# A change to a kernel

A Trainium2 kernel in Tile. Each change is traced through the code before it is run; then its result is given, and at the end why.

## The inputs

From the reference program:

~~~python
D_MODEL = 1024
BATCH = 1
SEQ = 1024
DEPTH = 1
DEC_BATCH = 8
DEC_SEQ = 1
PAST_LEN = 4096
PAGE_SIZE = 128
DILATED_PATTERNS = ((128, 1), (512, 4), (2048, 16))
N_GROUPS = 3
HEADS_PER_GROUP = 4
HEAD_DIM = 64
ATTN_WIDTH = N_GROUPS * HEADS_PER_GROUP * HEAD_DIM
ATTN_OUT_WIDTH = HEADS_PER_GROUP * HEAD_DIM
ATTN_BLOCK = 128
ATTN_SCALE = HEAD_DIM ** -0.5
ROPE_DIM = HEAD_DIM // 4
ROPE_THETA = 500000.0
RET_HEADS = 4
RET_QK_DIM = 128
RET_V_DIM = 256
RET_QK_WIDTH = RET_HEADS * RET_QK_DIM
RET_V_WIDTH = RET_HEADS * RET_V_DIM
RET_CHUNK = 128
RET_ROPE_THETA = 10000.0
IN_WIDTH = 3 * ATTN_WIDTH + 2 * RET_QK_WIDTH + 2 * RET_V_WIDTH + 2 * D_MODEL
D_FF = ((-(-8 * D_MODEL // 3)) + 255) // 256 * 256
DEEPNORM_ALPHA = (2 * DEPTH) ** 0.25
DEEPNORM_BETA = (8 * DEPTH) ** -0.25
LN_EPS = 1e-5
GN_EPS = 1e-6
kernel_name = 'hybrid_dilated_retention_decoder_step'
_drawn_inputs = setup_inputs
def setup_inputs(seed: int = 0) -> dict:
    key = jax.random.key(seed)
    ks = iter(jax.random.split(key, 40))
    D = D_MODEL
    fan = D ** -0.5
    beta = DEEPNORM_BETA
    def nrm(shape, scale=1.0):
        return jax.random.normal(next(ks), shape, jnp.float32) * scale
    inputs = {}
    inputs['x_prompt'] = nrm((BATCH, SEQ, D))
    inputs['x_sample'] = nrm((DEC_BATCH, DEC_SEQ, D))
    for window, _ in DILATED_PATTERNS:
        L = min(window, PAST_LEN)
        inputs['cache_k_w%d' % window] = nrm((DEPTH, DEC_BATCH, L, HEADS_PER_GROUP, HEAD_DIM))
        inputs['cache_v_w%d' % window] = nrm((DEPTH, DEC_BATCH, L, HEADS_PER_GROUP, HEAD_DIM))
    inputs['state_retention'] = nrm((DEPTH, DEC_BATCH, RET_HEADS, RET_QK_DIM, RET_V_DIM), 0.1)
    inputs['c_prompt'] = nrm((BATCH, D))
    inputs['c_sample'] = nrm((DEC_BATCH, D))
    inputs['w_ada'] = nrm((DEPTH, D, 6 * D), 0.5 * fan)
    inputs['b_ada'] = nrm((DEPTH, 6 * D), 0.02)
    inputs['w_in'] = jnp.concatenate([
        nrm((DEPTH, D, ATTN_WIDTH), fan),
        nrm((DEPTH, D, ATTN_WIDTH), fan),
        nrm((DEPTH, D, ATTN_WIDTH), beta * fan),
        nrm((DEPTH, D, RET_QK_WIDTH), fan),
        nrm((DEPTH, D, RET_QK_WIDTH), fan),
        nrm((DEPTH, D, RET_V_WIDTH), beta * fan),
        nrm((DEPTH, D, RET_V_WIDTH), fan),
        nrm((DEPTH, D, 2 * D), fan),
    ], axis=-1)
    inputs['w_att_out'] = nrm((DEPTH, ATTN_OUT_WIDTH, D), beta * ATTN_OUT_WIDTH ** -0.5)
    inputs['w_ret_out'] = nrm((DEPTH, RET_V_WIDTH, D), beta * RET_V_WIDTH ** -0.5)
    inputs['w_o'] = nrm((DEPTH, D, D), beta * fan)
    inputs['ln1_g'] = 1.0 + nrm((DEPTH, D), 0.02)
    inputs['ln1_b'] = nrm((DEPTH, D), 0.02)
    inputs['w_ffn_in'] = nrm((DEPTH, D, 2 * D_FF), beta * fan)
    inputs['w_ffn_out'] = nrm((DEPTH, D_FF, D), beta * D_FF ** -0.5)
    inputs['ln2_g'] = 1.0 + nrm((DEPTH, D), 0.02)
    inputs['ln2_b'] = nrm((DEPTH, D), 0.02)
    return inputs
def setup_inputs(seed=0):
    import zlib
    import numpy as np
    out = dict(_drawn_inputs(seed))
    spreads = {}
    factors = {'w_att_out': 8.0, 'ln1_g': 21.507, 'ln1_b': 21.182, 'ln2_g': 20.312, 'ln2_b': 21.816}
    for name, (base, spread) in spreads.items():
        noise = np.random.default_rng([zlib.crc32(name.encode()), seed]).standard_normal(out[name].shape)
        drawn = base * np.exp(spread * noise) if base else spread * noise
        out[name] = __import__('jax').numpy.asarray(drawn.astype(out[name].dtype))
    for name, factor in factors.items():
        out[name] = (out[name] * factor).astype(out[name].dtype)
    return out
~~~

## The kernel

This version passes the check below. Parts that the changes do not touch are left out, as marked.

~~~python
import math
from collections import deque
from contextlib import ExitStack
import numpy as np
import concourse.bass as bass
import concourse.tile as tile
from concourse import mybir
from concourse._compat import with_exitstack
from concourse.masks import make_identity
F32 = mybir.dt.float32
F32R = mybir.dt.float32r
AF = mybir.ActivationFunctionType
OP = mybir.AluOpType
AX = mybir.AxisListType
PSUM = bass.MemoryType.PSUM
D = 1024
S = 1024
NB = 8
T = S + NB
KC = D // 128
TCH = ((0, 384), (384, 384), (768, 264))
PATTERNS = ((128, 1), (512, 4), (2048, 16))
D_FF = 2816
FFC = D_FF // 128
PORTIONS = (6, 6, 6, 4)
TLAST = ((640, 392), (0, 384), (384, 256))
ALPHA = 2.0 ** 0.25
ATT_SCALE = 0.125
NEG = -1.0e30
C_QA, C_KA, C_VA, C_RQ, C_RK, C_RV, C_RG, C_GA, C_GB = (
    0, 768, 1536, 2304, 2816, 3328, 4352, 5376, 6400)
N_SLOTS = 34
GAMMA = [1.0 - 2.0 ** (-5.0 - h) for h in range(4)]
CC_MASK1, CC_MASK3, CC_CAUSAL, CC_VS, CC_EPS, CC_EB, CC_END = 0, 256, 384, 512, 516, 520, 584
def host_constants():
    pos = np.concatenate([np.arange(S), np.full(NB, 4096)]).astype(np.float32)
    def angles(rot, theta):
        half = rot // 2
        arg = np.float32(-math.log(theta)) * np.arange(half, dtype=np.float32) * np.float32(2.0 / rot)
        inv = np.exp(arg.astype(np.float64)).astype(np.float32)
        ang = (pos[:, None] * inv[None, :]).astype(np.float32).astype(np.float64)
        return np.cos(ang).T.astype(np.float32), np.sin(ang).T.astype(np.float32)
    rope = np.zeros((4, 128, T), np.float32)
    c, s = angles(16, 500000.0)
    rope[0] = 1.0
    for h in range(2):
        b = 64 * h
        rope[0, b:b + 8], rope[0, b + 8:b + 16] = c, c
        rope[1, b:b + 8], rope[1, b + 8:b + 16] = -s, s
    c, s = angles(128, 10000.0)
    rope[2, :64], rope[2, 64:] = c, c
    rope[3, :64], rope[3, 64:] = -s, s
    cc = np.zeros((128, CC_END), np.float32)
    i = np.arange(128)[:, None]
    j = np.arange(256)[None, :]
    dist = i + 128 - j
    cc[:, CC_MASK1:CC_MASK3] = np.where((dist >= 0) & (dist <= 128), 0.0, NEG)
    j = np.arange(128)[None, :]
    cc[:, CC_MASK3:CC_CAUSAL] = np.where((i % 2 == j % 2) & (i >= j), 0.0, NEG)
    cc[:, CC_CAUSAL:CC_VS] = (i <= j)
    lane = np.arange(128, dtype=np.float64)
    for h in range(4):
        cc[:, CC_VS + h] = GAMMA[h] ** (-(lane + 1)) * 128.0 ** -0.5
        cc[:, CC_EPS + h] = 1e-6 * GAMMA[h] ** (-2 * (lane + 1))
    for b in range(NB):
        cc[:, CC_EB + 8 * b + b] = 1.0
    return rope, cc
class Slots:
    def __init__(self):
        self.free_list = deque()
        self.of = {}
        self.n = 0
    def add(self, pool, count, prefix):
        for i in range(count):
            self.free_list.append((pool, f"{prefix}{i}"))
    def alloc(self, shape=(128, T), dtype=F32, name="slot"):
        pool, tag = self.free_list.popleft()
        self.n += 1
        t = pool.tile(list(shape), dtype, tag=tag, name=f"{name}_{self.n}")
        self.of[id(t)] = (pool, tag, t)
        return t
    def free(self, *tiles):
        for t in tiles:
            pool, tag, _ = self.of.pop(id(t))
            self.free_list.append((pool, tag))
@with_exitstack
def tile_hybrid_decoder_step(ctx: ExitStack, tc: tile.TileContext, a, o):
# ... lines 88 to 90 left out
    keep = ctx.enter_context(tc.tile_pool(name="keep", bufs=1))
    slot_pool = ctx.enter_context(tc.tile_pool(name="slots", bufs=1))
    stream = ctx.enter_context(tc.tile_pool(name="stream", bufs=3))
    psum = ctx.enter_context(tc.tile_pool(name="psum", bufs=1, space=PSUM))
    dram = ctx.enter_context(tc.tile_pool(name="scratch", bufs=1, space=bass.MemoryType.DRAM))
    wk_ctx = tc.tile_pool(name="work", bufs=1)
    wk = wk_ctx.__enter__()
    slots = Slots()
    slots.add(slot_pool, N_SLOTS, "s")
    def bank(tag, shape, bufs):
        full = psum.tile([128, 512], F32, tag=tag, name="ps_" + tag, bufs=bufs)
        rows, inner = shape[0], shape[1:]
        n = int(np.prod(inner))
        ap = full[:rows, :n]
        if len(inner) == 2:
            ap = ap.rearrange("p (a b) -> p a b", a=inner[0])
        elif len(inner) == 3:
            ap = ap.rearrange("p (a b c) -> p a b c", a=inner[0], b=inner[1])
        return ap
    def dbank(shape=(128, 512)):
        return bank("d", shape, 3)
    def abank(shape=(128, 512)):
        return bank("a", shape, 2)
    def bbank(shape=(128, 512)):
        return bank("b", shape, 2)
    def obank(shape=(128, 512)):
        return bank("o", shape, 1)
    ident = keep.tile([128, 128], F32, name="ident")
    make_identity(nc, ident)
    modT = keep.tile([128, 48, 9], F32, name="modT")
    bT = keep.tile([128, 48], F32, name="bT")
    cs = keep.tile([128, 8, 41], F32R, name="cs")
    hd = keep.tile([128, 8, 40], F32R, name="hd")
    eps = keep.tile([128, 2], F32, name="eps")
    nc.vector.memset(eps[:, 0:1], 1e-5)
    nc.vector.memset(eps[:, 1:2], 1e-6)
    def split(raw, hi, lo):
        nc.scalar.copy(hi, raw)
        nc.vector.tensor_sub(lo, raw, hi.bitcast(F32))
    rolling = [False]
    copies = []
    tick = keep.tile([1, 1], F32, name="tick")
    def roll(hi):
        if copies and copies[0] is None:
            copies.pop(0)
        elif copies:
            tk = keep.tile([1, 1], F32, tag="tk", name="tk", bufs=8)
            nc.vector.tensor_copy(tk[:], hi[0:1, 0, 0:1].bitcast(F32))
            ins = nc.gpsimd.tensor_copy(tick[:], tk[:])
            with tc.issue_after(ins.ins):
                dma_o.dma_start(*copies.pop(0))
    def wload(src, shape, raw=None):
        if raw is None:
            raw = stream.tile(list(shape), F32, tag="raw", name="w_raw")
        dma_w.dma_start(raw[:], src)
        hi = stream.tile(list(shape), F32R, tag="hi", name="w_hi")
        lo = stream.tile(list(shape), F32R, tag="lo", name="w_lo")
        split(raw[:], hi[:], lo[:])
        if rolling[0]:
            roll(hi)
        return hi, lo
    def wcols(w, c0, nk=8, k0=0):
        return wload(w[128 * k0:128 * (k0 + nk), c0:c0 + 128].rearrange("(k p) c -> p k c", p=128),
                     (128, nk, 128))
    def mm3(ps, w, acts, t0, n, k0=0, first=True, last=True):
        whi, wlo = w
        nk = len(acts)
        for k, (xhi, xlo) in enumerate(acts):
            f, l = first and k == 0, last and k == nk - 1
            nc.tensor.matmul(ps, whi[:, k0 + k, :], xhi[:, t0:t0 + n], start=f, stop=False)
            nc.tensor.matmul(ps, whi[:, k0 + k, :], xlo[:, t0:t0 + n], start=False, stop=False)
            nc.tensor.matmul(ps, wlo[:, k0 + k, :], xhi[:, t0:t0 + n], start=False, stop=l)
    def dense(w, acts, evac, chunks=TCH, k0=0):
        for t0, n in chunks:
            ps = dbank((128, n))
            mm3(ps, w, acts, t0, n, k0)
            evac(t0, n, ps)
    w_ada, w_in = a["w_ada"], a["w_in"]
    def ada_finish(ps, chunks):
# ... lines 170 to 172 left out
        else:
            m1, m2 = [wk.tile([9, n], F32, tag="kk", name="m", bufs=2) for _ in range(2)]
# ... lines 175 to 188 left out
        if n > 256:
            slots.free(m1, m2)
    def ada_mm(ps, k0, whi, wlo):
        for k in range(whi.shape[1]):
            for i, w in enumerate((whi, wlo)):
                nc.tensor.matmul(ps, cs[:, k0 + k, :], w[:, k], start=k0 + k + i == 0,
                                 stop=k0 + k == 7 and i == 1)
    ada_left = list(range(4, 12))
    def ada_step():
        if ada_left:
            cg = ada_left.pop(0)
            ps = dbank((41, 512))
            for k0 in range(0, 8, 2):
                hi, lo = wload(w_ada[128 * k0:128 * k0 + 256, 512 * cg:512 * cg + 512]
                               .rearrange("(k p) c -> p k c", p=128), (128, 2, 512))
                ada_mm(ps, k0, hi, lo)
            ada_finish(ps, range(4 * cg, 4 * cg + 4))
    SHIFT1, SCALE1, GATE1, SHIFT2, SCALE2, GATE2 = range(0, 48, 8)
    cst = wk.tile([128, CC_END], F32, name="cst")
# ... lines 208 to 223 left out
    pb = bbank((128, 48))
# ... lines 225 to 237 left out
    def first_k(k):
        for (whi, wlo), pss in zip(first, first_ps):
            for ps, (t0, n) in zip(pss, TCH):
                xhi, xlo = hT[k]
                nc.tensor.matmul(ps, whi[:, k, :], xhi[:, t0:t0 + n], start=k == 0, stop=False)
                nc.tensor.matmul(ps, whi[:, k, :], xlo[:, t0:t0 + n], start=False, stop=False)
                nc.tensor.matmul(ps, wlo[:, k, :], xhi[:, t0:t0 + n], start=False, stop=k == 7)
    def load_first(p):
        raw = slots.alloc((128, 8, 128), name="wf_raw")
        dma_w.dma_start(raw[:], w_in[:, C_QA + 128 * p:C_QA + 128 * p + 128]
                        .rearrange("(k p) c -> p k c", p=128))
        hi = slots.alloc((128, 8, 128), F32R, name="wf_hi")
        lo = slots.alloc((128, 8, 128), F32R, name="wf_lo")
        split(raw[:], hi[:], lo[:])
        slots.free(raw)
        first.append((hi, lo))
    ada_src = w_ada[:, :2048].rearrange("(k p) (s f) -> p k s f", p=128, s=2)
    for k in range(8):
        ps = obank((41, 256))
        for kh in range(2):
            raw = slots.alloc((128, 4, 2, 128), name="ada_raw")
            hi, lo = [stream.tile([128, 4, 256], F32R, tag=t, name="w_" + t) for t in ("hi", "lo")]
# ... lines 260 to 267 left out
        for half in range(2):
# ... lines 269 to 278 left out
        hi, lo = slots.alloc(dtype=F32R, name="h_hi"), slots.alloc(dtype=F32R, name="h_lo")
# ... lines 280 to 287 left out
    def form_a(c0, tok_ap, out_v, dec_dram, scale=None):
        w = [wload(w_in[512 * kh:512 * kh + 512, c0:c0 + 256].rearrange("(k p) c -> p k c", p=128),
                   (128, 4, 256)) for kh in range(2)]
        for pr in range(4):
# ... lines 292 to 304 left out
        ps = dbank((40, 256))
# ... lines 306 to 309 left out
        dl = wk.tile([NB, 256], F32, tag="kk", name="dl", bufs=2)
# ... lines 311 to 313 left out
    if True:
# ... lines 315 to 318 left out
        dq = dram.tile([3, NB, 768], F32, name="dq")
        dx = dram.tile([3, 36, S], F32, name="dx")
        dw = dram.tile([3, 4, S], F32, name="dw")
# ... lines 322 to 326 left out
        OG = []
        for g, (win, dil) in enumerate(PATTERNS):
            ls = min(dil, 8)
            qk = []
            for c0 in (C_QA, C_KA):
                for p in range(2):
                    dst = slots.alloc(name="qk")
                    def evac(t0, n, ps, dst=dst):
                        sh = wk.tile([128, 384], F32, tag="sh", name="sh", bufs=2)
                        t1 = wk.tile([128, 384], F32, tag="t1", name="t1", bufs=2)
# ... lines 337 to 362 left out
            def tok_ap(x, bi):
                if dil == 1:
                    return x[:, 128 * bi:128 * bi + 128]
                if dil == 4:
                    return x[:, :S].rearrange("p (b i r) -> p b r i", b=2, r=4)[:, bi % 2, bi // 2, :]
                return x[:, :S].rearrange("p (v j) -> p j v", j=8)[:, bi]
            V = [slots.alloc((128, 4, 256), name="V") for _ in range(2)]
            form_a(C_VA + 256 * g, tok_ap, V, dq[2, :, 256 * g:256 * g + 256])
            for n_, src in enumerate((qT, kT)):
# ... lines 372 to 374 left out
                tk = wk.tile([NB, 256], F32, tag="kk", name="tk", bufs=2)
# ... lines 376 to 378 left out
            st = wk.tile([128, 8, 36], F32, tag="st", name="st", bufs=2)
            nc.vector.memset(st[:], 0.0)
            X = slots.alloc((36, S), name="X")
            pst = None
            for bi in range(8):
# ... lines 384 to 391 left out
                mx = wk.tile([128, 4], F32, tag="mx", name="mx", bufs=3)
# ... lines 393 to 398 left out
                for h in range(4):
                    p, hh = h // 2, h % 2
                    t = wk.tile([128, 256], F32, tag="pm", name="pm", bufs=5)
# ... lines 402 to 409 left out
                PT = []
                for q0 in range(0, ntr, 4):
# ... lines 412 to 415 left out
                    t = wk.tile([128, 4, 128], F32, tag="PT", name="PT", bufs=2)
# ... lines 417 to 447 left out
            for bi in blocks:
# ... lines 449 to 451 left out
                kk = wk.tile([128, 256], F32, tag="kk", name="kk", bufs=2)
# ... lines 453 to 462 left out
        NBt = wk.tile([128, 3, 32], F32, name="NBt")
        Lt = wk.tile([128, 3, 32], F32, name="Lt")
        nM = wk.tile([128, 32], F32, name="nM")
# ... lines 466 to 490 left out
    def rstd(dst, var, e):
        nc.scalar.activation(dst, var, AF.Sqrt, bias=e, scale=1.0)
        nc.vector.reciprocal(dst, dst)
    gated = []
    if True:
# ... lines 496 to 498 left out
        for g in range(3):
            L = PATTERNS[g][0]
            for n_, nm in ((1, "k"), (2, "v")):
                src, dst = a["cache_%s%d" % (nm, g)], o["sample_%s%d" % (nm, g)]
                for b in range(NB):
                    d_, s_ = [t.rearrange("l c -> (l c)") for t in (dst[b, :L - 1], src[b, 1:])]
                    if L == 2048:
                        copies.extend([None] * 2)
                    copies.append(tuple(t.rearrange("(p f) -> p f", p=128) for t in (d_, s_)))
                copies.append((dst[:, L - 1, :], dq[n_, :, 256 * g:256 * g + 256]))
        def decode_attention():
            qtok, ktok, vtok = [slots.alloc((NB, 768), name="tok") for _ in range(3)]
            for n_, t in enumerate((qtok, ktok, vtok)):
                dma_o.dma_start(t[:], dq[n_])
            sc = wk.tile([128, 3, NB, 4], F32, name="sc")
# ... lines 514 to 527 left out
            sall = [slots.alloc((NB, 2, 3, 129), name="sall") for _ in range(2)]
            for g in range(3):
# ... lines 530 to 532 left out
                for i in range(2):
                    nc.vector.tensor_copy(sall[i][:, :, g, 0:128], ps[:, 2 * i:2 * i + 2, :])
            pr = slots.alloc((NB, 12, 64), name="qkn")
            nc.vector.tensor_mul(pr[:], qtok[:].rearrange("p (a d) -> p a d", d=64),
                                 ktok[:].rearrange("p (a d) -> p a d", d=64))
            sn = wk.tile([NB, 12], F32, name="sn")
            nc.vector.tensor_reduce(sn[:], pr[:], axis=AX.X, op=OP.add)
            slots.free(pr)
# ... lines 541 to 543 left out
            mx = wk.tile([NB, 4], F32, name="dmx")
            ls_ = wk.tile([NB, 4], F32, name="dl")
# ... lines 546 to 560 left out
            pT = wk.tile([128, 3, NB, 4], F32, name="pT")
            nc.vector.tensor_copy(pT[:], ps.rearrange("p (g h) b -> p g b h", g=3))
            acc = [slots.alloc((128, 16, 64), name="pv") for _ in range(2)]
            for g, (win, dil) in enumerate(PATTERNS):
                for half in range(2):
                    b0 = 4 * half
# ... lines 567 to 575 left out
            ps = abank((NB, 256))
            for b in range(NB):
                nc.tensor.matmul(ps, eb[:, b, :],
                                 acc[b // 4][:, 4 * (b % 4):4 * (b % 4) + 4, :].rearrange("p h d -> p (h d)"),
                                 start=b == 0, stop=b == NB - 1)
            slots.free(*acc)
            vn = slots.alloc((NB, 3, 4, 64), name="vn")
            for i in range(2):
# ... lines 584 to 597 left out
            slots.free(vn, qtok, ktok, vtok, *sall)
        for h in range(4):
# ... lines 600 to 602 left out
            for c0 in (C_RQ, C_RK):
                dst = slots.alloc(name="rqk")
                def evac(t0, n, ps, dst=dst):
                    sw = wk.tile([128, 384], F32, tag="sh", name="sw", bufs=2)
                    t1 = wk.tile([128, 384], F32, tag="t1", name="t1", bufs=2)
                    nc.scalar.copy(sw[0:64, :n], ps[64:128])
                    nc.scalar.copy(sw[64:128, :n], ps[0:64])
                    nc.vector.tensor_mul(t1[:, :n], ps, rc[:, t0:t0 + n])
                    nc.vector.tensor_mul(sw[:, :n], sw[:, :n], rs[:, t0:t0 + n])
                    nc.vector.tensor_add(dst[:, t0:t0 + n], t1[:, :n], sw[:, :n])
                dense(wcols(w_in, c0 + 128 * h), hT, evac)
                qk.append(dst)
                ada_step()
            q, k = qk
            V = [slots.alloc((128, 4, 256), name="rV") for _ in range(2)]
            if h == 3:
                slots.free(rc, rs)
            dv = dram.tile([NB, 256], F32, name=f"dv{h}")
# ... lines 621 to 625 left out
            mv = wk.tile([128, 8, 2], F32, tag="mv", name="mv", bufs=2)
            rt = wk.tile([128, 8], F32, tag="rt", name="rt", bufs=2)
            R = None
            for c in range(8):
# ... lines 630 to 633 left out
                kt = wk.tile([128, 128], F32, tag="kt", name="kt", bufs=2)
# ... lines 635 to 637 left out
                sT = wk.tile([128, 128], F32, tag="sT", name="sT", bufs=2)
# ... lines 639 to 645 left out
                Rn = wk.tile([128, 256], F32, tag="R", name="R", bufs=3)
# ... lines 647 to 650 left out
                R = Rn
                ob = osb[c // 4][:, c % 4, :]
                nc.scalar.copy(ob, po)
                st6 = wk.tile([128, 6], F32, tag="st6", name="st6", bufs=4)
# ... lines 655 to 669 left out
            kd = wk.tile([128, NB], F32, tag="kd", name="kd", bufs=2)
            nc.vector.tensor_scalar(kd[:], k[:, S:T], 128.0 ** -0.5, None, op0=OP.mult)
            qm = wk.tile([128, NB, NB], F32, tag="qm", name="qm", bufs=2)
# ... lines 673 to 692 left out
            st6 = wk.tile([NB, 6], F32, tag="st6d", name="st6d", bufs=2)
            mvd = wk.tile([NB, 2], F32, tag="mvd", name="mvd", bufs=2)
            rd = wk.tile([NB, 1], F32, tag="rd", name="rd", bufs=2)
            od = wk.tile([NB, 256], F32, tag="kk", name="od", bufs=2)
# ... lines 697 to 705 left out
            for kk in range(2):
                def evac(t0, n, ps, g_=gt[kk]):
                    sg = wk.tile([128, 384], F32, tag="t1", name="sg", bufs=2)
                    nc.scalar.activation(sg[:, :n], ps, AF.Silu)
                    nc.vector.tensor_mul(g_[:, t0:t0 + n], g_[:, t0:t0 + n], sg[:, :n])
                dense(wcols(w_in, C_RG + 256 * h + 128 * kk), hT, evac)
                ada_step()
            if h == 0:
                decode_attention()
    wk_ctx.__exit__(None, None, None)
    late = ctx.enter_context(tc.tile_pool(name="late", bufs=1))
    slots.add(late, 6, "e")
    oa = []
    for p in range(2):
        hi, lo = slots.alloc(dtype=F32R, name="oa_hi"), slots.alloc(dtype=F32R, name="oa_lo")
        split(o_att[p][:], hi[:], lo[:])
        slots.free(o_att[p])
        oa.append((hi, lo))
    rolling[0] = True
    A, G = [], []
    for f in range(8):
        A.append(slots.alloc(name="A"))
        def sig(t0, n, ps, dst=A[f]):
            nc.scalar.activation(dst[:, t0:t0 + n], ps, AF.Sigmoid)
        def mul(t0, n, ps, dst=A[f]):
            nc.vector.tensor_mul(dst[:, t0:t0 + n], dst[:, t0:t0 + n], ps)
        dense(wcols(w_in, C_GA + 128 * f), hT, sig)
        dense(wcols(a["w_att_out"], 128 * f, nk=2), oa, mul)
    for hi, lo in oa:
        slots.free(hi, lo)
    for f in range(8):
        G.append(slots.alloc(name="G"))
        def sig(t0, n, ps, dst=G[f]):
            nc.scalar.activation(dst[:, t0:t0 + n], ps, AF.Sigmoid)
        dense(wcols(w_in, C_GB + 128 * f), hT, sig)
    for hi, lo in hT:
        slots.free(hi, lo)
    gs = [(slots.alloc(dtype=F32R, name="g_hi"), slots.alloc(dtype=F32R, name="g_lo")) for _ in range(8)]
    for t0, n in TCH:
# ... lines 745 to 748 left out
    mix = []
    for f in range(8):
        hi, lo = slots.alloc(dtype=F32R, name="m_hi"), slots.alloc(dtype=F32R, name="m_lo")
        def evac(t0, n, ps):
            c = slice(t0, t0 + n)
            nc.vector.tensor_mul(G[f][:, c], G[f][:, c], ps)
            nc.vector.tensor_add(A[f][:, c], A[f][:, c], G[f][:, c])
            split(A[f][:, c], hi[:, c], lo[:, c])
# ... lines 757 to 759 left out
    for hi, lo in gs:
        slots.free(hi, lo)
    lnp = late.tile([128, 2, 8], F32, name="lnp")
# ... lines 763 to 769 left out
    G2 = late.tile([128, 8, 9], F32, name="G2")
    B2 = late.tile([128, 8, 9], F32, name="B2")
# ... lines 772 to 774 left out
    nc.vector.tensor_tensor(B2[:], modT[:, SCALE2:SCALE2 + 8, :], lb, op=OP.mult)
    nc.vector.tensor_add(B2[:], B2[:], modT[:, SHIFT2:SHIFT2 + 8, :])
    lna = late.tile([128, 2, 8], F32, name="lna")
    nc.vector.tensor_scalar(lna[:], lnp[:], ALPHA, None, op0=OP.mult)
    def ln_stats(z, rows):
        st = late.tile([128, 2, 6], F32, tag="bn", name="bn", bufs=2)
        mv = late.tile([128, 2], F32, tag="bnmv", name="bnmv", bufs=2)
        r = late.tile([128, 1], F32, tag="bnr", name="bnr", bufs=2)
        for i in range(2):
            nc.vector.bn_stats(st[:rows, i, :], z[:rows, 512 * i:512 * i + 512])
        nc.vector.bn_aggr(mv[:rows], st[:rows].rearrange("p a b -> p (a b)"))
        rstd(r[:rows], mv[:rows, 1:2], eps[:rows, 0:1])
        return mv, r
    def layer_norm(z, rows):
        mv, r = ln_stats(z, rows)
        nc.vector.tensor_scalar(z[:rows], z[:rows], mv[:rows, 0:1], r[:rows],
                                op0=OP.subtract, op1=OP.mult)
    def blocks(t0, n):
        b = [(t, 128) for t in range(t0, min(t0 + n, S), 128)]
        return b + [(S, NB)] if t0 + n > S else b
    xr = dram.tile([128, 8, T], F32, name="xr")
    rolling[0] = False
    h2 = [(slots.alloc(dtype=F32R, name="h2_hi"), slots.alloc(dtype=F32R, name="h2_lo")) for _ in range(8)]
    for t0, n in TLAST:
        gm = [slots.alloc((128, 2, 512), name="gm") for _ in range(4)]
        m = min(n, S - t0)
        for f in range(8):
            ps = dbank((128, n))
            mm3(ps, wcols(a["w_o"], 128 * f), mix, t0, n)
# ... lines 804 to 808 left out
        for tb, rows in blks:
# ... lines 810 to 822 left out
            xa = slots.alloc((128, 8, rows), name="xa")
            for half in range(2):
                pb = bbank((128, 4, rows))
                for j in range(4):
                    f = 4 * half + j
                    nc.tensor.transpose(pb[:, j, :], x[:rows, 128 * f:128 * f + 128], ident[:rows, :rows])
                for j in range(4):
                    f = 4 * half + j
                    nc.scalar.activation(xa[:, f, :], pb[:, j, :], AF.Identity, bias=lna[:, 1, f:f + 1],
                                         scale=lna[:, 0, f:f + 1])
                tm = late.tile([128, 4, 128], F32, tag="tm", name="tm", bufs=2)
                c4 = slice(4 * half, 4 * half + 4)
                if tb < S:
                    for j in range(4):
                        f = 4 * half + j
                        nc.vector.tensor_scalar(tm[:, j, :], pb[:, j, :], G2[:, f, 8:9], B2[:, f, 8:9],
                                                op0=OP.mult, op1=OP.add)
                else:
                    nc.vector.tensor_mul(tm[:, :, :NB], pb, G2[:, c4, 0:NB])
                    nc.vector.tensor_add(tm[:, :, :NB], tm[:, :, :NB], B2[:, c4, 0:NB])
                for j in range(4):
                    f = 4 * half + j
                    split(tm[:, j, :rows], h2[f][0][:, tb:tb + rows], h2[f][1][:, tb:tb + rows])
            dma_o.dma_start(xr[:, :, tb:tb + rows], xa[:])
            slots.free(x, xa)
    for hi, lo in mix:
        slots.free(hi, lo)
    rolling[0] = True
    acc = []
    for f in range(8):
        t = slots.alloc(name="acc")
        dma_o.dma_start(t[:], xr[:, f, :])
        acc.append(t)
    def add_out(f, t0, n, ps):
        m = min(n, S - t0)
        c = acc[f][:, t0:t0 + m]
        nc.vector.scalar_tensor_tensor(c, ps[:, :m], modT[:, GATE2 + f, 8:9], c, op0=OP.mult, op1=OP.add)
        if n > m:
            t8 = late.tile([128, NB], F32, tag="t8", name="t8", bufs=2)
            nc.vector.tensor_mul(t8[:], ps[:, m:n], modT[:, GATE2 + f, 0:NB])
            nc.vector.tensor_add(acc[f][:, S:T], acc[f][:, S:T], t8[:])
    w_fi, w_fo = a["w_ffn_in"], a["w_ffn_out"]
    f0 = 0
    for pi, np_ in enumerate(PORTIONS):
        last = pi == len(PORTIONS) - 1
        ff = []
        for f in range(f0, f0 + np_):
            wg = wcols(w_fi, 128 * f)
            wu = wcols(w_fi, D_FF + 128 * f)
            hi, lo = slots.alloc(dtype=F32R, name="ff_hi"), slots.alloc(dtype=F32R, name="ff_lo")
            for t0, n in TLAST:
                pg = dbank((128, n))
                mm3(pg, wg, h2, t0, n)
                tm = late.tile([128, 512], F32, tag="tm", name="tm", bufs=2)
# ... lines 877 to 880 left out
                split(tm[:, :n], hi[:, t0:t0 + n], lo[:, t0:t0 + n])
            ff.append((hi, lo))
        if not last:
            for f in range(8):
                dense(wcols(w_fo, 128 * f, nk=np_, k0=f0), ff, lambda t0, n, ps: add_out(f, t0, n, ps))
# ... lines 886 to 888 left out
    f0 -= np_
    for hi, lo in h2:
        slots.free(hi, lo)
    wres = []
    for fp in range(4):
        raw = stream.tile([128, np_, 256], F32, tag="raw", name="w_raw")
        dma_w.dma_start(raw[:], w_fo[128 * f0:128 * (f0 + np_), 256 * fp:256 * fp + 256]
                        .rearrange("(k p) c -> p k c", p=128))
        hi = slots.alloc((128, np_, 256), F32R, name="wr_hi")
        lo = slots.alloc((128, np_, 256), F32R, name="wr_lo")
        split(raw[:], hi[:], lo[:])
        wres.append((hi, lo))
    lngb = [slots.alloc((128, D), name="ln2") for _ in range(2)]
    for t, nm in zip(lngb, ("ln2_g", "ln2_b")):
        dma_o.dma_start(t[:], a[nm].unsqueeze(0).to_broadcast([128, D]))
    for t0, n in TLAST:
        ys = [(slots.alloc((128, D), name="y"), tb, rows) for tb, rows in blocks(t0, n)]
        for half in range(2):
# ... lines 907 to 911 left out
            for y, tb, rows in ys:
# ... lines 913 to 915 left out
                nc.scalar.copy(y[:rows, 512 * half:512 * half + 512], pz)
        for y, tb, rows in ys:
            mv, r = ln_stats(y, rows)
            nc.vector.scalar_tensor_tensor(y[:rows], y[:rows], mv[:rows, 0:1], lngb[0][:rows],
                                           op0=OP.subtract, op1=OP.mult)
            nc.vector.scalar_tensor_tensor(y[:rows], y[:rows], r[:rows], lngb[1][:rows],
                                           op0=OP.mult, op1=OP.add)
            dma_o.dma_start(o["y_prompt"][tb:tb + rows] if tb < S else o["y_sample"], y[:rows])
            slots.free(y)
OUTPUTS = ([("y_prompt", (S, D)), ("y_sample", (NB, D))]
# ... lines 926 to 939 left out
    for g, (w, _) in enumerate(PATTERNS):
# ... lines 941 to 946 left out
def kernel(**inputs):
# ... lines 948 to 952 left out
    a = {n: nc.dram_tensor(n, v.shape, F32, kind="ExternalInput").ap() for n, v in d.items()}
    o = {n: nc.dram_tensor(n, s, F32, kind="ExternalOutput").ap() for n, s in OUTPUTS}
# ... lines 955 to 959 left out
        for g, (w, _) in enumerate(PATTERNS):
# ... lines 961 to 966 left out
~~~

## The check

Each version is built for the chip and then run in the instruction-level simulator with its race detector on. The run must end, and the outputs must be finite and agree with the reference within bounds. A version can fail by a data race, a semaphore race, a deadlock, NaN or inf, wrong values, a read of memory that it has not written, or a refusal by the build. The simulator fills memory that was never written with NaN and refuses most reads of bytes that still belong to an earlier tile. Tile gives a tile its slot at its first write; tiles of one tag take their slots in the order in which the code first writes them, while other ready work may be reordered; a deadlock over slots is found when the kernel is built.

## Change 1, to the kernel above

~~~diff
--- before.py
+++ after.py
@@ -30,6 +30,7 @@
 C_QA, C_KA, C_VA, C_RQ, C_RK, C_RV, C_RG, C_GA, C_GB = (
     0, 768, 1536, 2304, 2816, 3328, 4352, 5376, 6400)
 N_SLOTS = 34
+DEC = ((0, 1), (0, 1))
 GAMMA = [1.0 - 2.0 ** (-5.0 - h) for h in range(4)]
 CC_MASK1, CC_MASK3, CC_CAUSAL, CC_VS, CC_EPS, CC_EB, CC_END = 0, 256, 384, 512, 516, 520, 584
 def host_constants():
@@ -124,9 +125,9 @@
     eps = keep.tile([128, 2], F32, name="eps")
     nc.vector.memset(eps[:, 0:1], 1e-5)
     nc.vector.memset(eps[:, 1:2], 1e-6)
-    def split(raw, hi, lo):
+    def split(raw, hi, lo, eng=nc.vector):
         nc.scalar.copy(hi, raw)
-        nc.vector.tensor_sub(lo, raw, hi.bitcast(F32))
+        eng.tensor_sub(lo, raw, hi.bitcast(F32))
     rolling = [False]
     copies = []
     tick = keep.tile([1, 1], F32, name="tick")
@@ -139,19 +140,18 @@
             ins = nc.gpsimd.tensor_copy(tick[:], tk[:])
             with tc.issue_after(ins.ins):
                 dma_o.dma_start(*copies.pop(0))
-    def wload(src, shape, raw=None):
-        if raw is None:
-            raw = stream.tile(list(shape), F32, tag="raw", name="w_raw")
+    def wload(src, shape, eng=nc.vector):
+        raw = stream.tile(list(shape), F32, tag="raw", name="w_raw")
         dma_w.dma_start(raw[:], src)
         hi = stream.tile(list(shape), F32R, tag="hi", name="w_hi")
         lo = stream.tile(list(shape), F32R, tag="lo", name="w_lo")
-        split(raw[:], hi[:], lo[:])
+        split(raw[:], hi[:], lo[:], eng)
         if rolling[0]:
             roll(hi)
         return hi, lo
-    def wcols(w, c0, nk=8, k0=0):
+    def wcols(w, c0, nk=8, k0=0, eng=nc.vector):
         return wload(w[128 * k0:128 * (k0 + nk), c0:c0 + 128].rearrange("(k p) c -> p k c", p=128),
-                     (128, nk, 128))
+                     (128, nk, 128), eng)
     def mm3(ps, w, acts, t0, n, k0=0, first=True, last=True):
         whi, wlo = w
         nk = len(acts)
@@ -507,9 +507,6 @@
                     copies.append(tuple(t.rearrange("(p f) -> p f", p=128) for t in (d_, s_)))
                 copies.append((dst[:, L - 1, :], dq[n_, :, 256 * g:256 * g + 256]))
         def decode_attention():
-            qtok, ktok, vtok = [slots.alloc((NB, 768), name="tok") for _ in range(3)]
-            for n_, t in enumerate((qtok, ktok, vtok)):
-                dma_o.dma_start(t[:], dq[n_])
             sc = wk.tile([128, 3, NB, 4], F32, name="sc")
             for g, (win, dil) in enumerate(PATTERNS):
                 for half in range(2):
@@ -525,6 +522,10 @@
                                             kt[:].rearrange("p b (h d) -> p (b h) d", h=4),
                                             axis=AX.X, op=OP.add)
                     slots.free(kt, qb)
+            yield
+            qtok, ktok = [slots.alloc((NB, 768), name="tok") for _ in range(2)]
+            for n_, t in enumerate((qtok, ktok)):
+                dma_o.dma_start(t[:], dq[n_])
             sall = [slots.alloc((NB, 2, 3, 129), name="sall") for _ in range(2)]
             for g in range(3):
                 ps = bbank((NB, 4, 128))
@@ -532,12 +533,10 @@
                     nc.tensor.transpose(ps[:, h, :], sc[:, g, :, h], ident[:])
                 for i in range(2):
                     nc.vector.tensor_copy(sall[i][:, :, g, 0:128], ps[:, 2 * i:2 * i + 2, :])
-            pr = slots.alloc((NB, 12, 64), name="qkn")
-            nc.vector.tensor_mul(pr[:], qtok[:].rearrange("p (a d) -> p a d", d=64),
-                                 ktok[:].rearrange("p (a d) -> p a d", d=64))
+            nc.vector.tensor_mul(qtok[:], qtok[:], ktok[:])
             sn = wk.tile([NB, 12], F32, name="sn")
-            nc.vector.tensor_reduce(sn[:], pr[:], axis=AX.X, op=OP.add)
-            slots.free(pr)
+            nc.vector.tensor_reduce(sn[:], qtok[:].rearrange("p (a d) -> p a d", d=64), axis=AX.X, op=OP.add)
+            slots.free(qtok, ktok)
             for i in range(2):
                 nc.vector.tensor_copy(sall[i][:, :, :, 128],
                                       sn[:].rearrange("p (g h) -> p h g", g=3)[:, 2 * i:2 * i + 2])
@@ -560,6 +559,7 @@
                     nc.tensor.transpose(ps[:, 4 * g + h, :], sall[h // 2][:, h % 2, g, 0:128], ident[:8, :8])
             pT = wk.tile([128, 3, NB, 4], F32, name="pT")
             nc.vector.tensor_copy(pT[:], ps.rearrange("p (g h) b -> p g b h", g=3))
+            yield
             acc = [slots.alloc((128, 16, 64), name="pv") for _ in range(2)]
             for g, (win, dil) in enumerate(PATTERNS):
                 for half in range(2):
@@ -573,13 +573,15 @@
                     if g:
                         nc.vector.tensor_add(acc[half][:], acc[half][:], vt[:])
                         slots.free(vt)
+            yield
             ps = abank((NB, 256))
             for b in range(NB):
                 nc.tensor.matmul(ps, eb[:, b, :],
                                  acc[b // 4][:, 4 * (b % 4):4 * (b % 4) + 4, :].rearrange("p h d -> p (h d)"),
                                  start=b == 0, stop=b == NB - 1)
             slots.free(*acc)
-            vn = slots.alloc((NB, 3, 4, 64), name="vn")
+            vtok, vn = slots.alloc((NB, 768), name="vtok"), slots.alloc((NB, 3, 4, 64), name="vn")
+            dma_o.dma_start(vtok[:], dq[2])
             for i in range(2):
                 nc.vector.tensor_copy(sn[:].rearrange("p (g h) -> p h g", g=3)[:, 2 * i:2 * i + 2],
                                       sall[i][:, :, :, 128])
@@ -595,7 +597,9 @@
                 nc.tensor.transpose(pt[:, p, :], od[:, 0, 128 * p:128 * p + 128], ident[:8, :8])
             for p in range(2):
                 nc.vector.tensor_copy(o_att[p][:, S:T], pt[:, p, :])
-            slots.free(vn, qtok, ktok, vtok, *sall)
+            slots.free(vn, vtok, *sall)
+            yield
+        decode = decode_attention()
         for h in range(4):
             gam = GAMMA[h]
             gC = gam ** 128
@@ -612,8 +616,9 @@
                     nc.vector.tensor_add(dst[:, t0:t0 + n], t1[:, :n], sw[:, :n])
                 dense(wcols(w_in, c0 + 128 * h), hT, evac)
                 qk.append(dst)
-                ada_step()
             q, k = qk
+            if h in DEC[0]:
+                next(decode)
             V = [slots.alloc((128, 4, 256), name="rV") for _ in range(2)]
             if h == 3:
                 slots.free(rc, rs)
@@ -709,9 +714,10 @@
                     nc.scalar.activation(sg[:, :n], ps, AF.Silu)
                     nc.vector.tensor_mul(g_[:, t0:t0 + n], g_[:, t0:t0 + n], sg[:, :n])
                 dense(wcols(w_in, C_RG + 256 * h + 128 * kk), hT, evac)
-                ada_step()
-            if h == 0:
-                decode_attention()
+                if h >= 2:
+                    ada_step()
+            if h in DEC[1]:
+                next(decode)
     wk_ctx.__exit__(None, None, None)
     late = ctx.enter_context(tc.tile_pool(name="late", bufs=1))
     slots.add(late, 6, "e")
@@ -721,7 +727,6 @@
         split(o_att[p][:], hi[:], lo[:])
         slots.free(o_att[p])
         oa.append((hi, lo))
-    rolling[0] = True
     A, G = [], []
     for f in range(8):
         A.append(slots.alloc(name="A"))
@@ -731,6 +736,9 @@
             nc.vector.tensor_mul(dst[:, t0:t0 + n], dst[:, t0:t0 + n], ps)
         dense(wcols(w_in, C_GA + 128 * f), hT, sig)
         dense(wcols(a["w_att_out"], 128 * f, nk=2), oa, mul)
+        if f % 2:
+            ada_step()
+    rolling[0] = True
     for hi, lo in oa:
         slots.free(hi, lo)
     for f in range(8):
@@ -774,17 +782,17 @@
     nc.vector.tensor_tensor(G2[:], modT[:, SCALE2:SCALE2 + 8, :], lg, op=OP.mult)
     nc.vector.tensor_tensor(B2[:], modT[:, SCALE2:SCALE2 + 8, :], lb, op=OP.mult)
     nc.vector.tensor_add(B2[:], B2[:], modT[:, SHIFT2:SHIFT2 + 8, :])
-    lna = late.tile([128, 2, 8], F32, name="lna")
-    nc.vector.tensor_scalar(lna[:], lnp[:], ALPHA, None, op0=OP.mult)
-    def ln_stats(z, rows):
-        st = late.tile([128, 2, 6], F32, tag="bn", name="bn", bufs=2)
+    def ln_aggr(st, rows):
         mv = late.tile([128, 2], F32, tag="bnmv", name="bnmv", bufs=2)
         r = late.tile([128, 1], F32, tag="bnr", name="bnr", bufs=2)
-        for i in range(2):
-            nc.vector.bn_stats(st[:rows, i, :], z[:rows, 512 * i:512 * i + 512])
         nc.vector.bn_aggr(mv[:rows], st[:rows].rearrange("p a b -> p (a b)"))
         rstd(r[:rows], mv[:rows, 1:2], eps[:rows, 0:1])
         return mv, r
+    def ln_stats(z, rows):
+        st = late.tile([128, 2, 6], F32, tag="bn", name="bn", bufs=2)
+        for i in range(2):
+            nc.vector.bn_stats(st[:rows, i, :], z[:rows, 512 * i:512 * i + 512])
+        return ln_aggr(st, rows)
     def layer_norm(z, rows):
         mv, r = ln_stats(z, rows)
         nc.vector.tensor_scalar(z[:rows], z[:rows], mv[:rows, 0:1], r[:rows],
@@ -792,7 +800,8 @@
     def blocks(t0, n):
         b = [(t, 128) for t in range(t0, min(t0 + n, S), 128)]
         return b + [(S, NB)] if t0 + n > S else b
-    xr = dram.tile([128, 8, T], F32, name="xr")
+    xr = dram.tile([T, D], F32, name="xr")
+    xo = dram.tile([T, D], F32, name="xo")
     rolling[0] = False
     h2 = [(slots.alloc(dtype=F32R, name="h2_hi"), slots.alloc(dtype=F32R, name="h2_lo")) for _ in range(8)]
     for t0, n in TLAST:
@@ -800,7 +809,7 @@
         m = min(n, S - t0)
         for f in range(8):
             ps = dbank((128, n))
-            mm3(ps, wcols(a["w_o"], 128 * f), mix, t0, n)
+            mm3(ps, wcols(a["w_o"], 128 * f, eng=nc.gpsimd), mix, t0, n)
             dst = gm[f // 2][:, f % 2, :]
             nc.scalar.activation(dst[:, :m], ps[:, :m], AF.Copy, scale=modT[:, GATE1 + f, 8:9])
             if n > m:
@@ -820,53 +829,86 @@
             if tb == blks[-1][0]:
                 slots.free(*gm)
             layer_norm(x, rows)
-            xa = slots.alloc((128, 8, rows), name="xa")
+            dma_o.dma_start(xr[tb:tb + rows], x[:rows])
             for half in range(2):
                 pb = bbank((128, 4, rows))
                 for j in range(4):
                     f = 4 * half + j
                     nc.tensor.transpose(pb[:, j, :], x[:rows, 128 * f:128 * f + 128], ident[:rows, :rows])
-                for j in range(4):
-                    f = 4 * half + j
-                    nc.scalar.activation(xa[:, f, :], pb[:, j, :], AF.Identity, bias=lna[:, 1, f:f + 1],
-                                         scale=lna[:, 0, f:f + 1])
                 tm = late.tile([128, 4, 128], F32, tag="tm", name="tm", bufs=2)
                 c4 = slice(4 * half, 4 * half + 4)
                 if tb < S:
                     for j in range(4):
                         f = 4 * half + j
-                        nc.vector.tensor_scalar(tm[:, j, :], pb[:, j, :], G2[:, f, 8:9], B2[:, f, 8:9],
-                                                op0=OP.mult, op1=OP.add)
+                        if half:
+                            nc.scalar.activation(tm[:, j, :], pb[:, j, :], AF.Identity, bias=B2[:, f, 8:9],
+                                                 scale=G2[:, f, 8:9])
+                        else:
+                            nc.vector.tensor_scalar(tm[:, j, :], pb[:, j, :], G2[:, f, 8:9], B2[:, f, 8:9],
+                                                    op0=OP.mult, op1=OP.add)
                 else:
                     nc.vector.tensor_mul(tm[:, :, :NB], pb, G2[:, c4, 0:NB])
                     nc.vector.tensor_add(tm[:, :, :NB], tm[:, :, :NB], B2[:, c4, 0:NB])
                 for j in range(4):
                     f = 4 * half + j
                     split(tm[:, j, :rows], h2[f][0][:, tb:tb + rows], h2[f][1][:, tb:tb + rows])
-            dma_o.dma_start(xr[:, :, tb:tb + rows], xa[:])
-            slots.free(x, xa)
+            slots.free(x)
     for hi, lo in mix:
         slots.free(hi, lo)
-    rolling[0] = True
-    acc = []
-    for f in range(8):
-        t = slots.alloc(name="acc")
-        dma_o.dma_start(t[:], xr[:, f, :])
-        acc.append(t)
-    def add_out(f, t0, n, ps):
+    acc = [slots.alloc(name="acc") for f in range(8)]
+    def add_out(f, t0, n, ps, fresh=False):
         m = min(n, S - t0)
         c = acc[f][:, t0:t0 + m]
+        if fresh:
+            nc.scalar.activation(c, ps[:, :m], AF.Copy, scale=modT[:, GATE2 + f, 8:9])
+            if n > m:
+                nc.vector.tensor_mul(acc[f][:, S:T], ps[:, m:n], modT[:, GATE2 + f, 0:NB])
+            return
         nc.vector.scalar_tensor_tensor(c, ps[:, :m], modT[:, GATE2 + f, 8:9], c, op0=OP.mult, op1=OP.add)
         if n > m:
             t8 = late.tile([128, NB], F32, tag="t8", name="t8", bufs=2)
             nc.vector.tensor_mul(t8[:], ps[:, m:n], modT[:, GATE2 + f, 0:NB])
             nc.vector.tensor_add(acc[f][:, S:T], acc[f][:, S:T], t8[:])
+    def bcast(names):
+        ts = []
+        for nm in names:
+            t = slots.alloc((128, D), name=nm)
+            dma_o.dma_start(t[:], a[nm].unsqueeze(0).to_broadcast([128, D]))
+            ts.append(t)
+        return ts
+    ln1 = bcast(("ln1_g", "ln1_b"))
+    for t in ln1:
+        nc.gpsimd.tensor_scalar(t[:], t[:], ALPHA, None, op0=OP.mult)
+    res_blocks = blocks(0, T)
+    def residual():
+        if not res_blocks:
+            return
+        tb, rows = res_blocks.pop(0)
+        x = slots.alloc((128, D), name="xres")
+        dma_o.dma_start(x[:rows], xr[tb:tb + rows])
+        for op, t in zip((OP.mult, OP.add), ln1):
+            nc.vector.tensor_tensor(x[:rows], x[:rows], t[:rows], op=op)
+        dma_o.dma_start(xo[tb:tb + rows], x[:rows])
+        slots.free(x)
+        if not res_blocks:
+            slots.free(*ln1)
+    def load_resident(f0, np_):
+        for fp in range(4):
+            raw = stream.tile([128, np_, 256], F32, tag="raw", name="w_raw")
+            dma_w.dma_start(raw[:], w_fo[128 * f0:128 * (f0 + np_), 256 * fp:256 * fp + 256]
+                            .rearrange("(k p) c -> p k c", p=128))
+            hi = slots.alloc((128, np_, 256), F32R, name="wr_hi")
+            lo = slots.alloc((128, np_, 256), F32R, name="wr_lo")
+            split(raw[:], hi[:], lo[:])
+            wres.append((hi, lo))
     w_fi, w_fo = a["w_ffn_in"], a["w_ffn_out"]
+    wres = []
     f0 = 0
     for pi, np_ in enumerate(PORTIONS):
         last = pi == len(PORTIONS) - 1
         ff = []
         for f in range(f0, f0 + np_):
+            rolling[0] = f >= 2
             wg = wcols(w_fi, 128 * f)
             wu = wcols(w_fi, D_FF + 128 * f)
             hi, lo = slots.alloc(dtype=F32R, name="ff_hi"), slots.alloc(dtype=F32R, name="ff_lo")
@@ -880,47 +922,55 @@
                 nc.vector.tensor_mul(tm[:, :n], tm[:, :n], pu)
                 split(tm[:, :n], hi[:, t0:t0 + n], lo[:, t0:t0 + n])
             ff.append((hi, lo))
-        if not last:
+            if pi:
+                residual()
+        if last:
+            load_resident(f0, np_)
+        else:
             for f in range(8):
-                dense(wcols(w_fo, 128 * f, nk=np_, k0=f0), ff, lambda t0, n, ps: add_out(f, t0, n, ps))
+                dense(wcols(w_fo, 128 * f, nk=np_, k0=f0), ff, lambda t0, n, ps: add_out(f, t0, n, ps, pi == 0))
             for hi, lo in ff:
                 slots.free(hi, lo)
         f0 += np_
     f0 -= np_
     for hi, lo in h2:
         slots.free(hi, lo)
-    wres = []
-    for fp in range(4):
-        raw = stream.tile([128, np_, 256], F32, tag="raw", name="w_raw")
-        dma_w.dma_start(raw[:], w_fo[128 * f0:128 * (f0 + np_), 256 * fp:256 * fp + 256]
-                        .rearrange("(k p) c -> p k c", p=128))
-        hi = slots.alloc((128, np_, 256), F32R, name="wr_hi")
-        lo = slots.alloc((128, np_, 256), F32R, name="wr_lo")
-        split(raw[:], hi[:], lo[:])
-        wres.append((hi, lo))
-    lngb = [slots.alloc((128, D), name="ln2") for _ in range(2)]
-    for t, nm in zip(lngb, ("ln2_g", "ln2_b")):
-        dma_o.dma_start(t[:], a[nm].unsqueeze(0).to_broadcast([128, D]))
+    ln2 = bcast(("ln2_g", "ln2_b"))
     for t0, n in TLAST:
-        ys = [(slots.alloc((128, D), name="y"), tb, rows) for tb, rows in blocks(t0, n)]
+        ys = []
+        for tb, rows in blocks(t0, n):
+            y = slots.alloc((128, D), name="y")
+            dma_o.dma_start(y[:rows], xo[tb:tb + rows])
+            st = late.tile([128, 2, 6], F32, tag="bny", name="bny", bufs=5)
+            ys.append((y, st, tb, rows))
         for half in range(2):
             for f in range(4 * half, 4 * half + 4):
                 ps = dbank((128, n))
                 c = slice(128 * (f % 2), 128 * (f % 2) + 128)
                 mm3(ps, (wres[f // 2][0][:, :, c], wres[f // 2][1][:, :, c]), ff, t0, n)
                 add_out(f, t0, n, ps)
-            for y, tb, rows in ys:
+            c = slice(512 * half, 512 * half + 512)
+            for y, st, tb, rows in ys:
                 pz = abank((rows, 512))
                 for j in range(4):
                     nc.tensor.transpose(pz[:, 128 * j:128 * j + 128], acc[4 * half + j][:, tb:tb + rows], ident[:])
-                nc.scalar.copy(y[:rows, 512 * half:512 * half + 512], pz)
-        for y, tb, rows in ys:
-            mv, r = ln_stats(y, rows)
-            nc.vector.scalar_tensor_tensor(y[:rows], y[:rows], mv[:rows, 0:1], lngb[0][:rows],
+                nc.vector.tensor_add(y[:rows, c], y[:rows, c], pz)
+                nc.vector.bn_stats(st[:rows, half, :], y[:rows, c])
+        for y, st, tb, rows in ys:
+            mv, r = ln_aggr(st, rows)
+            nc.vector.scalar_tensor_tensor(y[:rows], y[:rows], mv[:rows, 0:1], ln2[0][:rows],
                                            op0=OP.subtract, op1=OP.mult)
-            nc.vector.scalar_tensor_tensor(y[:rows], y[:rows], r[:rows], lngb[1][:rows],
-                                           op0=OP.mult, op1=OP.add)
-            dma_o.dma_start(o["y_prompt"][tb:tb + rows] if tb < S else o["y_sample"], y[:rows])
+            dst = o["y_prompt"][tb:tb + rows] if tb < S else o["y_sample"]
+            if t0 != TLAST[-1][0]:
+                nc.scalar.activation(y[:rows], y[:rows], AF.Copy, scale=r[:rows])
+                nc.gpsimd.tensor_add(y[:rows], y[:rows], ln2[1][:rows])
+                dma_o.dma_start(dst, y[:rows])
+            else:
+                for half in range(2):
+                    c = slice(512 * half, 512 * half + 512)
+                    nc.vector.scalar_tensor_tensor(y[:rows, c], y[:rows, c], r[:rows], ln2[1][:rows, c],
+                                                   op0=OP.mult, op1=OP.add)
+                    nc.sync.dma_start(dst[:, c], y[:rows, c])
             slots.free(y)
 OUTPUTS = ([("y_prompt", (S, D)), ("y_sample", (NB, D))]
            + [("prompt_%s%d" % (kv, g), (min(w, S), 256)) for g, (w, _) in enumerate(PATTERNS) for kv in "kv"]
~~~

### Trace

1. Hunks in order.
- `DEC = ((0, 1), (0, 1))`: new constant.
- `split`, `wload`, `wcols` gain `eng`; `wload` loses `raw`.
- `decode_attention` becomes a generator with four `yield`s. The `qtok`/`ktok` loads move to stage 2, `pr` is replaced by an in-place product, `vtok` loads in stage 4.
- Head loop: `ada_step()` leaves the q/k loop, runs in the gate loop for `h >= 2`; `next(decode)` twice for h = 0, 1.
- A loop, after `wk_ctx.__exit__`: `ada_step()` on odd `f`; `rolling[0] = True` moves behind it. Touches pool `wk` tag "kk", `slots`, PSUM tag "d", `modT`.
- `lna` removed; `ln_aggr` split out of `ln_stats`.
- `xr` becomes `[T, D]`, `xo` is new; the `w_o` split subtracts on GpSimd.
- `xa` removed; half 1 of `tm` moves to ScalarE.
- `acc` is no longer preloaded; `fresh` path in `add_out`.
- `bcast`, `ln1`, `residual`, `load_resident` are new; `rolling[0] = f >= 2`.
- Final loop: `y` loaded from `xo`, tag "bny" with `bufs=5`, a new epilogue.

2. Generator stages. h=0 runs stage 1 (`sc`) after q/k and stage 2 (`sall`, `pT`) at the end of the head. h=1 runs stage 3 (`acc`) and stage 4 (`o_att[p][:, S:T]`). Four `next` calls meet four `yield`s, so no StopIteration. All four run before `wk_ctx.__exit__`, so `sc`, `sn` and `pT` come from an open pool. No PSUM tile crosses a `yield`: `ps` is copied to `pT` before the second one, and `abank` is taken after the third. `qtok` is freed after its reduce; whether the hidden lines 541 to 560 still name it cannot be seen. `vtok` is loaded from `dq[2]`, which `form_a` received as `dq[2, :, 256 * g:256 * g + 256]` for all three g.

3. Count of `ada_step`. `ada_left` holds cg 4 to 11, eight entries. h=2 and h=3 give two calls each (cg 4 to 7); f = 1, 3, 5, 7 give cg 8 to 11. The total is eight. Chunks 16 to 47 of `modT` are first read in printed code at `G2`/`B2` (`SCALE2` = 32, `SHIFT2` = 24), after f = 7. Any further call in hidden lines finds the list shorter or empty and does no harm.

4. Does `ada_finish` allocate from the closed pool? The last four steps run after `wk_ctx.__exit__(None, None, None)`. The printed `else` branch reads `wk.tile([9, n], F32, tag="kk", ...)`. The function ends with `if n > 256: slots.free(m1, m2)`; `Slots.free` pops `self.of[id(t)]`, so for n > 256 the two tiles must have come from `slots.alloc`. `ada_step` passes `dbank((41, 512))`. The line setting `n` and lines 175 to 188 are left out; the printed free line points the 512-wide case at `slots`, which stays open.

5. Slot count in the A loop: 34 + 6 = 40. Held at f = 7: `hT` 16, `oa` 4, `A` 8, and the retention outputs (`gt`, two per head, 8) = 36. `m1`, `m2` bring 38, which fits. Other hidden holders are not visible. In the head loop there are 34 slots: through h=1, `sall` (2) is held throughout and `acc` (2) from stage 3, beside `hT` 16, `rc`/`rs` 2, `o_att` 2, `gt` 2+2, q/k 2, `V` 2, `osb` 2: 34 if none is freed earlier, with `m1`/`m2` no longer needed there. The frees lie in hidden lines, so the total cannot be formed; this stays open.

6. Slot count in the FFN. Held: `h2` 16, `acc` 8, `ln1` 2 = 26. Portion 0 adds `ff` 12 = 38. Portion 1, f = 11: 38 plus `xres` = 39. `res_blocks = blocks(0, T)` gives eight blocks of 128 and `(1024, 8)`. Calls at f = 6 to 11 take six, f = 12, 13, 14 take three, and `ln1` is freed at f = 14. Last portion: 16 + 8 + `ff` 8 = 32, then `load_resident` allocates 8 more: exactly 40, with `h2` freed only afterwards. `popleft` succeeds with none spare, provided `A`, `G` and `gm` were freed, which the old code also needed for its 36. Final loop: `acc` 8, `ff` 8, `wres` 8, `ln2` 2, `y` up to 4 = 30. A `wr_hi` tile is 4 × 256 × 4 = 4096 bytes, inside the 4128-byte slot.

7. Are all cache copies issued? `copies` per name: g=0 gives 9, g=1 gives 9, g=2 gives 8 × 3 + 1 = 25; for k and v, 86 entries, one popped per rolling `wload`. Rolling loads now: G loop 8; the mix loop (hidden line, eight `w_ret_out` column loads while the flag is still true) 8; FFN f = 2 to 21, two each, 40; `w_fo` 3 × 8 = 24, with the flag true since f = 5, 11, 17 ≥ 2. The sum is 80, six short of 86.

8. Checking step 7 against the old code. Old: A loop 16, G 8, mix 8, FFN 44, `w_fo` 24 = 100 ≥ 86. New: the A loop is outside the window (−16) and f = 0, 1 lose 4, giving 80. The `w_o` loads run under `rolling[0] = False`, and `load_resident` calls `dma_w.dma_start` directly without `roll`. `mix` needs one weight block per f in lines 757 to 759; a doubled count there is not suggested by `dense`, which loads once for three chunks. No printed line drains `copies` at the end; the kernel body closes on `slots.free(y)`, and the diff context of lines 886 to 888 shows only frees and `f0 += np_`.

9. Which entries remain? The order is k0 (1–9), v0 (10–18), k1 (19–27), v1 (28–36), k2 (37–61), v2 (62–86). In v2, batch b occupies 62+3b to 64+3b, the real copy last. Entry 80 is the first `None` of b = 6. Left over: `None`, copy b=6 (82), two `None`, copy b=7 (85), and the last-row copy from `dq` (86). So `sample_v2[6, :2047]`, `sample_v2[7, :2047]` and `sample_v2[:, 2047, :]` are never written. The simulator fills unwritten memory with NaN, and no instruction reads these bytes, so they surface in the output check.

10. Data flow of the residual. `xr[tb:tb + rows]` is written for every block of `TLAST` (640–1023 and the sample rows, 0–383, 384–639). `residual` computes x·(α·g) + α·b for all nine blocks, matching the old `lna` affine. `xo` is complete by f = 14, before the `y` loads. `fresh` is true only for pi = 0, where `TCH` covers all 1032 columns; the last chunk has m = 256, n = 264, so `acc[f][:, S:T]` is written.

11. Legality of new operands. The GpSimd instructions touch `raw`, `hi`, `lo`, `ln1`, `y`, `ln2`, all SBUF; the Trainium skill page "PSUM — Partial Sum Buffer" bars only PSUM for that engine. Whether GpSimd may write an `F32R` output the Trainium skill does not say; a refusal stays possible. `tensor_add(y, y, pz)` has one PSUM input. Tag "bny": 4, 3 and 2 tiles per chunk against five slots, each chunk's released by `ln_aggr` within that chunk, so no cycle forms.

12. Weighing. A build refusal (GpSimd `F32R` output, slots in step 5, hidden lines of `ada_finish`) would come first but is only possible. The shortfall of 80 pops against 86 entries holds on every schedule, and rests on the printed counts plus eight hidden mix loads. The forecast is that the build and run finish and `sample_v2` holds NaN.

Verdict before the run: it produces NaN or inf (chance of passing: 12 in 100).

### Result

The version produced NaN or inf.

~~~text
output 0 (1, 1024, 1024): relative error 1.486e-06 (under 2e-2 is asked for); farthest at (0, 452, 1012): -152.12742614746094 for -152.12823486328125
output 1 (8, 1, 1024): relative error 1.185e-06 (under 2e-2 is asked for); farthest at (6, 0, 997): -57.744239807128906 for -57.744441986083984
output 2 (1, 1, 128, 4, 64): relative error 5.098e-07 (under 2e-2 is asked for); farthest at (0, 0, 6, 0, 26): -2.066349983215332 for -2.0663537979125977
output 3 (1, 1, 128, 4, 64): relative error 5.067e-07 (under 2e-2 is asked for); farthest at (0, 0, 3, 3, 50): -2.0778939723968506 for -2.0778920650482178
output 4 (1, 1, 512, 4, 64): relative error 5.096e-07 (under 2e-2 is asked for); farthest at (0, 0, 63, 1, 27): -1.5660946369171143 for -1.5660984516143799
output 5 (1, 1, 512, 4, 64): relative error 5.109e-07 (under 2e-2 is asked for); farthest at (0, 0, 133, 0, 57): 2.331676483154297 for 2.331678867340088
output 6 (1, 1, 1024, 4, 64): relative error 5.159e-07 (under 2e-2 is asked for); farthest at (0, 0, 17, 0, 55): -3.184156894683838 for -3.184152841567993
output 7 (1, 1, 1024, 4, 64): relative error 5.100e-07 (under 2e-2 is asked for); farthest at (0, 0, 530, 2, 23): -2.035916805267334 for -2.035914421081543
output 8 (1, 1, 4, 128, 256): relative error 3.080e-06 (under 2e-2 is asked for); farthest at (0, 0, 3, 71, 244): 0.43545132875442505 for 0.435389906167984
output 9 (1, 8, 128, 4, 64): relative error 4.831e-08 (under 2e-2 is asked for); farthest at (0, 1, 127, 0, 47): -0.24540182948112488 for -0.24539899826049805
output 10 (1, 8, 128, 4, 64): relative error 2.887e-08 (under 2e-2 is asked for); farthest at (0, 1, 127, 0, 51): -1.0960315465927124 for -1.0960299968719482
output 11 (1, 8, 512, 4, 64): relative error 2.403e-08 (under 2e-2 is asked for); farthest at (0, 5, 511, 1, 63): -2.5871262550354004 for -2.5871291160583496
[cut]
~~~

## Trying a fix

Step 9, with the count of step 7: outputs 0 to 11 agree, and the cut message hides `sample_v2`. A repair must make pops cover entries. Halving the `None` spacers leaves 70 entries for 80 pops, keeping both delayed `rolling` windows; rolling at `f` = 0, 1 gives only 84.

~~~diff
--- before.py
+++ after.py
@@ -504,5 +504,5 @@
                     d_, s_ = [t.rearrange("l c -> (l c)") for t in (dst[b, :L - 1], src[b, 1:])]
                     if L == 2048:
-                        copies.extend([None] * 2)
+                        copies.extend([None])
                     copies.append(tuple(t.rearrange("(p f) -> p f", p=128) for t in (d_, s_)))
                 copies.append((dst[:, L - 1, :], dq[n_, :, 256 * g:256 * g + 256]))
~~~

Four lists of 9 and two of 17 make 70 entries, so the last `dq` row copy of `sample_v2` is popped with ten rolls spare. Even without the eight likely hidden mix loads, 72 remain. The 54 real copies and their destinations stay the same, so no slot is added. Large copies come closer together, but their destinations do not overlap. The remaining risk is a second fault in the cut part of the message. Chance of passing: 94 in 100.

The patched version passed the check.

The pass confirms that all 70 entries, the last a real copy, are popped; it was not run on a chip. It does not fix the pop total at 80. The patch cures the fault: no copy is left behind. It gives up one of the two `None` spacers before each 2048-window copy, and keeps the change whole. Draining `copies` after the FFN loop would be another place.

## Why change 1 failed

The rule comes from the code: `roll` pops at most one entry of `copies` per `wload` made while `rolling[0]` is true, a `None` costs a pop as a real copy does, and no printed line drains the list afterwards. Before the change about 100 rolling loads, eight of them in left-out mix lines, protected the same `[None] * 2` line. A chip would be harmed too: the DMAs are absent from the program, so those output bytes stay unwritten (not run).

The trace in hindsight. Step 7 decided it, and steps 8 and 9 confirmed the count and named the lost copies.

The 8 mix loads rested on left-out lines. The runs bound the total: the patched version passes with 70 entries, whose last is a real copy, so there are at least 70 pops, and the failure implies fewer than 86, which fits 80. The output named in step 9 is not confirmed by the printed part of the message.

Steps 2, 4 and 5 also rested on left-out lines. The build and run finished, which settles the `ada_finish` pool, the slot totals and the builder's acceptance of the GpSimd `F32R` output; chip behaviour of that output is not run. Step 1 is false where it lists pool `wk` tag "kk" among what the A loop touches: by the reading of step 4, the 512-wide `ada_step` takes `m1` and `m2` from `slots`.

To carry over. Where deferred DMAs are popped from a list by a hook on other loads, and a change alters the list or which loads run the hook, recount the enabled calls against the list length, padding entries included.
